# A change to a kernel

A Trainium2 kernel in raw Bass. Each change is traced through the code before it is run; then its result is given, and at the end why.

## The inputs

From the reference program:

~~~python
D_MODEL = 1024
BATCH = 1
SEQ = 512
DEPTH = 2
CHUNK = 64
N_MEM = 256
ROPE_THETA = 10000.0
LN_EPS = 1e-5
POOL_GROUPS = 4
POOL_GROUP_DIM = 128
POOL_WINDOWS = (2, 4, 8, 16)
POOL_WIDTH = POOL_GROUPS * POOL_GROUP_DIM
ATT_HEADS = 8
ATT_HEAD_DIM = 64
ATT_WIDTH = ATT_HEADS * ATT_HEAD_DIM
IDX_HEADS = 8
IDX_HEAD_DIM = 64
TOPK_MAX = 256
Q_BLOCK = 128
MEM_HEADS = 4
MEM_HEAD_DIM = 128
MEM_WIDTH = MEM_HEADS * MEM_HEAD_DIM
N_BRANCH = 3
BRANCH_WIDTH = 512
IN_WIDTHS = (POOL_WIDTH, ATT_WIDTH, ATT_WIDTH, ATT_WIDTH, IDX_HEADS * IDX_HEAD_DIM,
             IDX_HEAD_DIM, IDX_HEADS, MEM_WIDTH, N_BRANCH * D_MODEL)
D_IN = sum(IN_WIDTHS)
N_EXPERTS = 16
N_GROUPS = 4
EXPERTS_PER_GROUP = N_EXPERTS // N_GROUPS
TOP_K_EXPERTS = 2
GROUP_SCORE_TOPK = 2
D_EXPERT = 512
MOE_BLOCK = 128
DN_ALPHA = (2 * DEPTH) ** 0.25
DN_BETA = (8 * DEPTH) ** -0.25
DEPTH_2 = 1
D_MIX = D_MODEL
GDN_HEADS = 4
GDN_HEAD_DIM = 128
GDN_WIDTH = GDN_HEADS * GDN_HEAD_DIM
CONV_WIDTH = 5
def setup_inputs(seed=0):
    out = dict(first_inputs(seed))
    for name, value in second_inputs(seed + 1).items():
        if name != "x":
            out[name + "_2"] = value
    return out
def setup_inputs(seed=0):
    import zlib
    import numpy as np
    out = dict(_drawn_inputs(seed))
    spreads = {}
    factors = {'b_in': 2.771,
     'pool_scale': 7.681,
     'ffn1_norm_2': 6.005,
     'mix_norm_2': 4.627,
     'gdn_norm_w_2': 7.745,
     'q_norm_w_2': 8.0,
     'k_norm_w_2': 8.0,
     'rel_bias_2': 3.894,
     'ffn2_norm_2': 7.851}
    for name, (base, spread) in spreads.items():
        noise = np.random.default_rng([zlib.crc32(name.encode()), seed]).standard_normal(out[name].shape)
        drawn = base * np.exp(spread * noise) if base else spread * noise
        out[name] = jnp.asarray(drawn.astype(out[name].dtype))
    for name, factor in factors.items():
        out[name] = (out[name] * factor).astype(out[name].dtype)
    return out
~~~

## The kernel

This version passes the check below. Parts that the changes do not touch are left out, as marked.

~~~python
import concourse.bass as bass
import concourse.mybir as mybir
from contextlib import ExitStack
F32 = mybir.dt.float32
I32 = mybir.dt.int32
U32 = mybir.dt.uint32
ACT = mybir.ActivationFunctionType
ALU = mybir.AluOpType
AX = mybir.AxisListType
P = 128
S = 512
D = 1024
KC = D // P
NT = S // P
DEPTH = 2
N_MEM = 256
HEADS, HEAD_DIM = 8, 64
# ... lines 18 to 33 left out
D_FF = 2816
FC = D_FF // P
CH = 64
NCH = S // CH
# ... lines 38 to 41 left out
BIG_NEG = -1e30
HALF = S // 2
STEPS = 4
FF_PAIRS = FC
DOWN_CHUNKS = 3
FF_CHUNKS = FF_PAIRS + KC // 2 * DOWN_CHUNKS
FF_SUMS = FF_PAIRS + KC // 2
N_PROD = 7
LOWEST = -3e38
SLOTS, PAIR = 3, 2 * KC * P
LAYER_PAIRS = 39
LAYER_USES = LAYER_PAIRS // SLOTS
# ... lines 54 to 61 left out
G_POOL, G_Q, G_MQ, G_K, G_IQ, G_IK, G_V, G_IW, N_G = 0, 4, 8, 12, 16, 20, 21, 25, 26
MEM_GROUPS, MEM_HEAD = 8, 4
LIN_LAYER = MEM_GROUPS + N_G
ROT_GROUPS = [*range(G_IQ, G_IQ + 4), G_IK, *range(G_Q, G_Q + 4), *range(G_K, G_K + 4)]
N_ROT, ROT_IDX = len(ROT_GROUPS), 5
ORDER = [*range(G_IQ, G_IQ + 4), G_IK, G_IW, *range(G_Q, G_Q + 4), *range(G_K, G_K + 4), *range(G_POOL, G_POOL + 4),
# ... lines 68 to 70 left out
assert P <= N_SEL
H_Q, H_K, H_SQ, H_SK, H_V, H_Z, H_SV, H_AB, N_H = 0, 4, 8, 12, 16, 20, 24, 28, 29
CONV_GROUPS = [*range(H_Q, H_Q + 8), *range(H_V, H_V + 4)]
# ... lines 74 to 79 stand in the diff
OUT_BANKS = (0, 1, 6, 7, 2, 3, 4, 5)
TWO_PI = 6.283185307179586
PI_A, PI_B = 6.28125, 0.0019350051879882812
PI_C = TWO_PI - PI_A - PI_B
ROUND = 12582912.0
def two_blocks(nc, a, out):
    ctx = ExitStack()
    with ctx:
        def sb(name, cols, dt=F32, rows=P):
            return ctx.enter_context(nc.sbuf_tensor(name, [rows, cols], dt))
        def sem(name):
            return ctx.enter_context(nc.semaphore(name))
# ... lines 92 to 94 left out
        streamed = sb("streamed", SLOTS * PAIR)
        ring = [streamed[:, s * PAIR:(s + 1) * PAIR] for s in range(SLOTS)]
        xT = sb("xT", KC * S)
        xtok = sb("xtok", NT * D)
        arena = sb("arena", 30 * S + 13312)
        big, sr = arena[:, 0:30 * S], arena[:, 30 * S:30 * S + 13312]
        am = sb("am", KC * S)
        lnw = sb("lnw", NT * S)
        bias_p, bias_g = sb("bias_p", DEPTH * N_G), sb("bias_g", DEPTH * 24)
# ... lines 104 to 106 left out
        before = sb("before", PER_GROUP * PER_GROUP)
# ... lines 108 to 125 left out
        pb = [ctx.enter_context(nc.psum_tensor(f"pb{i}", [P, S], F32)) for i in range(8)]
# ... lines 127 to 129 left out
        def grp(t, g, n=1, w=S):
            if isinstance(g, int):
                return t[:, g * w:(g + n) * w]
            return t[:, bass.ds(g * w, n * w)]
        def cut(ap, n):
            return ap.rearrange("p (g n) -> p g n", n=n)
        at = [0]
# ... lines 137 to 143 left out
        at_idx = at[0]
        relu2 = [take(S) for _ in range(2)]
# ... lines 146 to 148 left out
        tmp = [take(S) for _ in range(2)]
        pw_b = take(S)
        vtok = grp(big, N_G, 4)
        merged = grp(big, G_K, 8)
        ln_par = lnw[:, :]
        xs, xsT = xT[:, 0:D], xT[:, D:2 * D]
        sil, hid, hT = (am[:, c * FW:(c + 1) * FW] for c in range(3))
        y_last = am[:, 3 * FW:3 * FW + D]
        ysb = [xT[:, 2 * D + s * DW:2 * D + (s + 1) * DW] for s in range(Y_BUFS)]
        assert 2 * D + Y_BUFS * DW <= KC * S and 3 * FW + D <= NT * S
        YG_AT = [SLOT, SLOT + 3 * PAIR, SLOT + 4 * PAIR, SLOT + 5 * PAIR]
        yg = [[arena[:, YG_AT[t] + k * D:YG_AT[t] + (k + 1) * D] for k in range(2)] for t in range(NT)]
        def piece(e, p):
# ... lines 162 to 167 stand in the diff
        w2_relay = sr[:, 13312 - S - RELAY:13312 - S]
        rat = [0]
        def rtile(cols):
            rat[0] += cols
            return rt[:, rat[0] - cols:rat[0]]
        r_score, r_biased, r_rank, r_pick, r_t = (rtile(NT * N_EXP) for _ in range(5))
        r_one, r_u = [rtile(NT * N_EXP) for _ in range(2)], [rtile(NT * N_EXP) for _ in range(2)]
        r_gsum, r_grank, r_nblk, r_end = (rtile(N_EXP) for _ in range(4))
        r_cmp = [sel, sr[:, at[0] - 3 * S:at[0] - S]]
# ... lines 177 to 183 left out
        at[0] = KC * S
# ... lines 185 to 193 left out
        at[0] = 0
        v2 = take(NT * S)
        at[0] = KC * S
# ... lines 197 to 205 left out
        at[0] = 0
        LW = GH * CH
# ... lines 208 to 218 left out
        of, ob = cat[:, 0:4 * S], lnw[:, :]
# ... lines 220 to 224 left out
        w_loaded = [sem(f"weights_loaded{s}") for s in range(SLOTS)]
        slot_free = sem("slot_free")
# ... lines 227 to 229 left out
        vt_ready, vt_copied = sem("v_transposed"), sem("v_copied")
        pool_w_loaded, oh_loaded = sem("pool_w_loaded"), sem("buckets_loaded")
        pool_in, pool_mixed, pool_done = sem("pool_in"), sem("pool_mixed"), sem("pool_done")
        adm_loaded, masks_ready, sparse_done = sem("adm_loaded"), sem("masks_ready"), sem("sparse_done")
        idx_ready, idx_copied, idx_used = sem("idx_ready"), sem("idx_copied"), sem("idx_used")
# ... lines 235 to 241 stand in the diff
        xtr_ready, xT_ready, xT_rest = sem("xtr_ready"), sem("xT_ready"), sem("xT_rest")
        sc_ready, sig_ready, pick_ready, rank_ready, dest_ready, route_ready = (
# ... lines 244 to 259 left out
        prod_ready, prod_read, ff_scaled, ff_silu = sem("products_ready"), sem("products_read"), sem("ff_scaled"), sem("ff_silu")
        w_summed, x_summed, h_summed = sem("weights_summed"), sem("inputs_summed"), sem("hidden_summed")
# ... lines 262 to 298 left out
        def factor(c, g, which, n=1):
            at = (2 * g + which) * (LW // 2)
            return TM[c % 2][:, at:at + n * (LW // 2)]
        def at_chunk(n, r):
            at = n * CH if r == 0 else (NCH - 1 - n) * CH
            return slice(at, at + CH)
# ... lines 305 to 310 left out
        def chunk_steps(c):
            return 3 if c >= FC and (c - FC) % DOWN_CHUNKS == 2 else STEPS
# ... lines 313 to 319 stand in the diff
            return SLOT - (e & 1) * SLOT
        def alone(eng):
            eng.sem_inc(passed, 1)
        block = ctx.enter_context(nc.Block())
        @block.sync
        def _(sp):
            sp.dma_start(memT, a["memT"]).then_inc(mem_loaded, 16)
            def copies_used(s, layers):
                if s < 2:
                    sp.wait_ge(up_ready, 2 * layers * N_BLK + 1 + s)
                else:
                    sp.wait_ge(y_ready, layers * N_BLK + 1)
            for l in range(DEPTH):
                def stream(first, n):
                    with sp.Fori(first, first + n) as i:
                        for s in range(SLOTS):
                            sp.wait_ge(slot_free, l * LAYER_PAIRS + i * SLOTS + s + 1)
                            alone(sp)
                            sp.dma_start(ring[s], a["w_layer"][bass.ds(l * LAYER_PAIRS + i * SLOTS + s, 1)]
                                         .rearrange("a p n -> p (a n)")).then_inc(w_loaded[s], 16)
                for s in range(SLOTS):
                    if l:
                        copies_used(s, l)
                    sp.wait_ge(slot_free, l * LAYER_PAIRS + s + 1)
                    sp.dma_start(ring[s], a["w_layer"][l * LAYER_PAIRS + s]).then_inc(w_loaded[s], 16)
                def load(e, p):
                    sp.dma_start(piece(e, p), a["w_moe"][bass.ds((l * N_EXP + e) * PIECES + p, 1)]
                                 .rearrange("a p n -> p (a n)")).then_inc(expert_loaded[p // 2], 16)
                def arrived(e, m):
                    sp.wait_ge(expert_loaded[m], (l * N_EXP + e + 1) * 32)
                    alone(sp)
                    sp.sem_inc(expert_here[m], 1)
                stream(1, 6)
                sp.wait_ge(att_done, l * NT + NT)
                alone(sp)
# ... lines 355 to 361 stand in the diff
                arrived(0, 0)
                load(1, 0)
# ... lines 364 to 366 left out
                sp.wait_ge(mix_ready, (l + 1) * 8)
                alone(sp)
# ... lines 369 to 372 left out
                sp.wait_ge(route_ready, l + 1)
                alone(sp)
                for e in range(2, N_EXP):
                    end = sp.value_load(blk_tab[0:1, 2 * N_BLK + e - 2:2 * N_BLK + e - 1], min_val=0, max_val=N_BLK)
                    for m in range(3):
                        arrived(e - 1, m)
                        if m < 2:
                            sp.wait_ge(up_ready, l * (2 * N_BLK) + 2 * end + 1 + m)
                        else:
                            sp.wait_ge(y_ready, l * N_BLK + end + 1)
# ... lines 383 to 387 left out
            for s in range(SLOTS):
                copies_used(s, DEPTH)
                sp.wait_ge(slot_free, DEPTH * LAYER_PAIRS + s + 1)
                sp.dma_start(ring[s], a["w_tail"][s]).then_inc(w_loaded[s], 16)
# ... lines 392 to 400 left out
            for j in range(SLOTS, TAIL_PAIRS):
                sp.wait_ge(slot_free, DEPTH * LAYER_PAIRS + j + 1)
                sp.dma_start(cut(ring[j % SLOTS], PAIR // 2), tail_slot(j)).then_inc(w_loaded[j % SLOTS], 16)
            for c in range(4):
                w = KC // 4 * S
                sp.wait_ge(xn_ready, 3 * KC + KC // 4 * (c + 1))
                sp.dma_start(out[:, c * w:(c + 1) * w], xns[3][:, c * w:(c + 1) * w]).then_inc(out_stored, 16)
            sp.wait_ge(out_stored, 4 * 16)
        @block.gpsimd
        def _(pool):
# ... lines 411 to 415 left out
            with pool.Fori(0, N_TILE) as j:
                pool.dma_start(xs_dram[bass.ds(j * P, P), :], zero).then_inc(xs_zeroed, 16)
# ... lines 418 to 429 left out
                last.then_inc(tok_done, 1)
            for l in range(DEPTH):
# ... lines 432 to 438 stand in the diff
                pool.wait_ge(dest_ready, l + 1)
                alone(pool)
                for k in range(2):
                    for t in range(NT):
                        pool.indirect_dma_start(
                            out=xs_dram, out_offset=bass.IndirectOffsetOnAxis(
# ... lines 445 to 459 left out
                pool.dma_start(ln_par, a["ln_par"][bass.ds(2 * l + 1, 1), :].rearrange("a n -> (a n)").partition_broadcast(P)).then_inc(ln_loaded, 16)
# ... lines 461 to 473 left out
                for t in range(NT):
                    for k in range(2):
                        pool.indirect_dma_start(
                            out=yg[t][k], out_offset=None, in_=ys_dram,
                            in_offset=bass.IndirectOffsetOnAxis(
# ... lines 479 to 485 stand in the diff
            pool.wait_ge(rel_copied, 2)
            pool.dma_start(bass.AP(tensor=rel_dram, offset=0, ap=[[P * 1024, HEADS], [1024, P], [1, 2 * S - 1]]), rel_row.unsqueeze(1).to_broadcast([HEADS, P, 2 * S - 1])).then_inc(rel_stored, 16)
            pool.wait_ge(rel_stored, 16)
            pool.dma_start(cut(hank, 896), bass.AP(tensor=rel_dram, offset=P - 1, ap=[[1023, P], [P * 1024, HEADS], [1, 896]])).then_inc(hank_loaded, 16)
# ... lines 490 to 521 left out
            pool.wait_ge(att_done, DEPTH * NT + NT)
# ... lines 523 to 533 left out
        def _(pe):
            mm = nc.tensor.matmul
            def pair(j, l=None, i=0, per=1):
                base = DEPTH * LAYER_USES if l is None else l * LAYER_USES
                pe.wait_ge(w_loaded[j % SLOTS], (base + (j // SLOTS + 1) + i * per) * 16)
                return ring[j % SLOTS]
            def unit(w, u, k):
                return w[:, (u * KC + k) * P:(u * KC + k + 1) * P]
            def linear(w, u, rhs, n, bank, cols=S, norm=None):
                pe.wait_ge(lin_free, n + 1)
                for k in range(KC):
# ... lines 545 to 548 left out
                    if k == 0 and u == 0:
                        last.then_inc(slot_free, 1)
# ... lines 551 to 580 left out
            pe.sem_inc(slot_free, SLOTS - 1)
            pe.sem_inc(xT_rest, 1)
            for ahead in (xT_ready, y_ready, pool_done):
                pe.sem_inc(ahead, 1)
# ... lines 585 to 592 stand in the diff
                    for g in groups:
                        linear(pair(g // 2, l), g % 2, memT, l * LIN_LAYER + g, g % 2, N_MEM)
                if l == 0:
# ... lines 596 to 598 left out
                def rotate(n):
# ... lines 600 to 602 left out
                    mm(pb[2 + n % 4][:], rot, grp(big, ROT_GROUPS[n]), start=True, stop=True).then_inc(rot_ready, 1)
# ... lines 604 to 606 left out
                for p in range(N_G):
# ... lines 608 to 617 left out
                    if p == AT_IW:
                        pe.wait_ge(vt_copied, 3 * l + 1)
# ... lines 620 to 623 left out
                    if p in AT_SCORE:
# ... lines 625 to 628 left out
                        pe.wait_ge(vt_copied, 3 * l + 2)
                        alone(pe)
                        for h in range(HEADS):
# ... lines 632 to 635 left out
                            mm(pb[6 + h % 2][:, 0:keys(b)], big[r:r + 64, (G_IQ + h // 2) * S + b * P:(G_IQ + h // 2) * S + (b + 1) * P],
                               big[r:r + 64, G_IK * S:G_IK * S + keys(b)], start=True, stop=True).then_inc(idx_ready, 1)
# ... lines 638 to 648 left out
                pe.wait_ge(vt_copied, 3 * l + 3)
                pe.wait_ge(pool_w_loaded, 16 * l + 16)
                for g in range(4):
                    pe.wait_ge(pool_in, l * 4 + g + 1)
                    mm(pb[4 + g][:], pw_b[:, g * P:(g + 1) * P], grp(big, G_POOL + g), start=True, stop=True).then_inc(pool_mixed, 1)
# ... lines 654 to 665 left out
                def values(x, pts):
                    b, h = divmod(x, ATT)
                    if h in (0, HEADS) and b:
                        pe.wait_ge(sparse_done if h == 0 else att_done, l * NT + b)
# ... lines 670 to 673 left out
                                       pts[u][:, t * P:(t + 1) * P], start=(t == 0), stop=(t == b)) for u in range(2)]
                        return both
                    h -= HEADS
# ... lines 677 to 707 stand in the diff
                    for k in range(KC):
# ... lines 709 to 715 stand in the diff
                        for x in range(4 * NT):
                            t, k = (x // 4, x % 4) if j else (x % NT, x // NT)
                            last = mm(pb[4 * n + t][:], merged[:, (4 * j + k) * S + t * P:(4 * j + k) * S + (t + 1) * P],
                                      w[:, k * S:(k + 1) * S], start=(j == 0 and k == 0), stop=(j == 1 and k == 3))
                            if x == 0:
                                last.then_inc(slot_free, 1)
# ... lines 722 to 837 left out
            def feed_forward(n):
                xn = xns[2 * n]
                def seven(c, u, low, high, sums, opens, closes, ready):
                    j = FF_FIRST[n] + c
                    steps = chunk_steps(c)
                    w = pair(j)
                    s1, s2, s4 = w_sum[c % 2]
                    def raw(q):
                        at = q // 2 * (PAIR // 2) + q % 2 * steps * P
                        return lambda i: w[:, at + i * P:at + (i + 1) * P]
                    def summed(t):
                        return lambda i: t[:, i * P:(i + 1) * P]
                    for p, (stat, mov) in enumerate((
                            (raw(0), lambda i: low(i, 0)), (raw(1), lambda i: high(i, 0)), (summed(s2), lambda i: sums(i, 1)),
# ... lines 852 to 860 stand in the diff
                            if p == 0 and i == 0:
                                last.then_inc(slot_free, 1)
                        if closes:
                            last.then_inc(prod_ready, 1)
                def x_ready(p, i):
# ... lines 866 to 872 stand in the diff
                for f in range(FC):
                    seven(f, f, x_low, x_high, x_sum, True, True, x_ready if f == 0 else lambda p, i: None)
                    if f == 0:
                        rms(2 * n)
                for q in range(KC // 2):
                    for part in range(DOWN_CHUNKS):
                        i0 = part * STEPS
                        h_low = lambda i, t: grp(big, hidden_pair(i0 + i)[0])[:, t * HALF:(t + 1) * HALF]
                        h_high = lambda i, t: grp(big, hidden_pair(i0 + i)[1])[:, t * HALF:(t + 1) * HALF]
# ... lines 882 to 888 stand in the diff
            pe.wait_ge(xT_rest, 2 * DEPTH + 1)
            feed_forward(0)
            pe.wait_ge(dn_free, KC)
            for g in range(N_H):
                linear(pair(34 + g // 2), g % 2, xns[1], DEPTH * LIN_LAYER + g, g % 2, norm=1 if g == 0 else None)
# ... lines 894 to 933 left out
            def values2(x, pts):
                b, h = divmod(x, HEADS)
                if h == 0 and b >= 2:
                    pe.wait_ge(att_done, DEPTH * NT + b - 1)
# ... lines 938 to 1122 left out
        def _(act):
            fn = nc.scalar.activation
            def heads(n0, count, width, buf_p, buf_pT, result=None):
                for step in range(count + 2):
                    if step < count:
                        h = step
                        act.wait_ge(lg_masked, n0 + h + 1)
                        fn(buf_p[h % 4][:, 0:width(h)], buf_p[h % 4][:, 0:width(h)], ACT.Exp, scale=-1.0,
                           bias=stat[:, 8 + h % 4:9 + h % 4], accum_out=stat[:, 16 + h % 4:17 + h % 4]).then_inc(exp_done, 1)
# ... lines 1132 to 1171 left out
            for l in range(DEPTH):
                def memory(l, groups):
                    for n in groups:
                        act.wait_ge(lin_ready, l * LIN_LAYER + n + 1)
                        dst = mk if n < 4 else mvf
                        fn(dst[:, n % 4 * N_MEM:(n % 4 + 1) * N_MEM], pb[n % 2][:, 0:N_MEM], ACT.Copy).then_inc(lin_free, 1)
# ... lines 1178 to 1182 left out
                for p in range(N_G):
                    act.wait_ge(lin_ready, L0 + p + 1)
                    fn(grp(big, ORDER[p]), pb[p % 2][:], ACT.Identity, bias=bias_p[:, bass.ds(l * N_G + ORDER[p], 1)]).then_inc(lin_free, 1)
                    if p == AT_MV:
# ... lines 1187 to 1190 left out
                        last.then_inc(vt_copied, 1)
                    if p == AT_IW:
                        act.wait_ge(vt_ready, 3 * l + 2)
                        fn(iw_tok[:, :], pb[6][:, 0:NT * 8], ACT.Copy, scale=float(HEADS ** -0.5 * HEAD_DIM ** -0.5)).then_inc(vt_copied, 1)
                    if p in AT_SCORE:
                        for h in range(HEADS):
# ... lines 1197 to 1202 left out
                            fn(relu2[h % 2][:, 0:w], pb[6 + h % 2][:, 0:w], ACT.Relu).then_inc(idx_copied, 1)
                    if p == AT_VT:
# ... lines 1205 to 1208 left out
                        last.then_inc(vt_copied, 1)
                for g in range(4):
                    act.wait_ge(pool_mixed, l * 4 + g + 1)
                    last = fn(grp(big, G_POOL + g), pb[4 + g][:], ACT.Copy, scale=pool_scale[:, bass.ds(l * 4 + g, 1)])
                last.then_inc(pool_done, 1)
                act.drain()
                def result(x):
                    b, h = divmod(x, ATT)
                    if h in (HEADS - 1, ATT - 1):
                        act.wait_ge(pv_ready, l * NT * ATT + x + 1)
                        alone(act)
                        g, bank, done = (G_Q, 4, sparse_done) if h < HEADS else (G_MQ, 5, att_done)
# ... lines 1221 to 1232 stand in the diff
                fn(r_score, pb[4][:, 0:NT * N_EXP], ACT.Sigmoid).then_inc(sig_ready, 1)
                def relay_w1(b, e):
                    act.wait_ge(expert_here[0], l * N_EXP + e + 1)
                    alone(act)
                    fn(cut(w1_relay, D_EXP - FW), cut(arena[:, bass.ds(slot_of(e), KC * D_EXP)], D_EXP)[:, :, FW:D_EXP], ACT.Copy).then_inc(w1_relayed, 1)
# ... lines 1238 to 1247 left out
                def copy_hT(b):
                    act.wait_ge(ht_ready, l * N_BLK + b + 1)
                    alone(act)
                    fn(hT, pb[6][:, 0:FW], ACT.Copy).then_inc(hT_ready, 1)
                def copy_y(b):
# ... lines 1253 to 1263 left out
                    fn(ysb[b % Y_BUFS], pb[2 + b % 2][:, 0:DW], ACT.Copy).then_inc(y_copied, 1)
# ... lines 1265 to 1269 left out
                for b in range(N_BLK):
# ... lines 1271 to 1275 left out
                    if b == 0:
                        act.wait_ge(last_turned, l + 1)
                        fn(last_selT, pb[7][:], ACT.Copy).then_inc(last_copied, 1)
# ... lines 1279 to 1346 left out
            def tile(n, r):
                at = n * S if r == 0 else (NCH - 1 - n) * S
# ... lines 1349 to 1410 left out
        def _(dve):
# ... lines 1412 to 1474 left out
            for l in range(DEPTH):
# ... lines 1476 to 1487 left out
                dve.wait_ge(vt_copied, 3 * l + 2)
# ... lines 1489 to 1514 left out
                for g in range(4):
# ... lines 1516 to 1526 left out
                    v.scalar_tensor_tensor(out=x[:, 16:S], in0=src[:, 16:S], scalar=1.0 / w, in1=x[:, 16:S], op0=ALU.mult, op1=ALU.subtract)
# ... lines 1528 to 1530 left out
                def prepare(x, low):
                    b, h = divmod(x, ATT)
                    bank = pb[LOGIT_BANKS[x % 4]]
                    if h < HEADS:
                        w = keys(b)
# ... lines 1536 to 1555 stand in the diff
                for n in range(2):
                    for t in range(NT):
                        dve.wait_ge(mix_ready, l * 2 * NT + n * NT + t + 1)
# ... lines 1559 to 1767 left out
            def weight_sums(n, c):
# ... lines 1769 to 1774 left out
                a11, a12, a21, a22 = (w[:, g * (PAIR // 2) + k * cols:g * (PAIR // 2) + (k + 1) * cols] for g in range(2) for k in range(2))
                s1, s2, s4 = (t[:, 0:cols] for t in w_sum[c % 2])
# ... lines 1777 to 1782 left out
            def input_sums(n):
                x = cut(xns[2 * n], S)
                b11, b12 = (x[:, 0:STEPS, t * HALF:(t + 1) * HALF] for t in range(2))
                b21, b22 = (x[:, STEPS:KC, t * HALF:(t + 1) * HALF] for t in range(2))
                t1, t2, t3, t4 = (cut(x_sums[:, t * STEPS * HALF:(t + 1) * STEPS * HALF], HALF) for t in range(4))
# ... lines 1788 to 1793 left out
            def hidden_sums(i):
                b1, b2 = (grp(big, f) for f in hidden_pair(i))
                t1, t2, t3, t4 = (act_sums[i][:, t * HALF:(t + 1) * HALF] for t in range(4))
# ... lines 1797 to 1802 left out
            def recombine(n, u, one, two):
                bank = [pb[p][:, 0:HALF] for p in range(N_PROD)]
                p1, u2, u3 = run
# ... lines 1806 to 1953 left out
            def prepare2(x, low):
                b, h = divmod(x, HEADS)
                at = h * 896 + (NT - 1 - b) * P
# ... lines 1957 to 2104 left out
def _constants():
# ... lines 2106 to 2109 left out
    half = i % HEAD_DIM < HEAD_DIM // 2
# ... lines 2111 to 2117 left out
    lnw = np.where(count > 0, np.log(np.maximum(count, 1)), BIG_NEG)
# ... lines 2119 to 2134 left out
def _layout(a):
# ... lines 2136 to 2139 left out
    def unit(w):
        return w.reshape(-1, P, w.shape[1]).transpose(1, 0, 2).reshape(P, -1)
# ... lines 2142 to 2148 left out
    def in_columns(w):
        pool, q, k, v, iq, ik, iw, mq, gates = np.split(w, cuts, axis=-1)
# ... lines 2151 to 2156 left out
    for l in range(DEPTH):
        main, gates = in_columns(a["w_in"][l])
# ... lines 2159 to 2213 left out
~~~

## The check

Each version is built for the chip and then run in the instruction-level simulator with its race detector on. The run must end, and the outputs must be finite and agree with the reference within bounds. A version can fail by a data race, a semaphore race, a deadlock, NaN or inf, wrong values, a read of memory that it has not written, or a refusal by the build. The simulator fills memory that was never written with NaN and refuses most reads of bytes that still belong to an earlier tile.

## Change 1, to the kernel above

~~~diff
--- before.py
+++ after.py
@@ -74,6 +74,8 @@
 N_NORM = 16
 V_AT = [18, 20, 22, 24]
 ATT = HEADS + MEM_HEADS
+MIXED = 3 * KC // 2
+PRODS, READS, W_SUMS, X_SUMS, H_SUMS = DEPTH * MIXED * 14, DEPTH * MIXED * 8, DEPTH * MIXED * 3, DEPTH, DEPTH * 3
 def keys(b):
     return (b + 1) * P
 LOGIT_BANKS = (0, 1, 6, 7)
@@ -162,6 +164,13 @@
             at = (0 if e % 2 else SLOT) + p * PAIR
             return arena[:, at:at + PAIR]
         assert at[0] == 2 * SLOT - 30 * S + S
+        gate_sums, br_sums = sr[:, at_idx:at_idx + 3 * S], sr[:, at_idx + 3 * S:at_idx + 3 * S + 3 * HALF]
+        br_out = sr[:, at_idx + 3 * S + 3 * HALF:at_idx + 3 * S + 7 * HALF]
+        firsts = [sr[:, at_idx + 3 * S + c * HALF:at_idx + 3 * S + (c + 1) * HALF] for c in (7, 8)]
+        partial = [sr[:, at[0] + (8 + c) * HALF:at[0] + (9 + c) * HALF] for c in range(6)]
+        gates = [am[:, c * 2 * S:(c + 1) * 2 * S] for c in range(2)]
+        xT_sums = [sr[:, at[0] + c * 4 * HALF:at[0] + (c + 1) * 4 * HALF] for c in range(2)] + [big[:, G_IK * S + c * 4 * HALF:G_IK * S + (c + 1) * 4 * HALF] for c in range(2)]
+        br_xs = [lnw[:, c * 2 * HALF:(c + 1) * 2 * HALF] for c in range(4)]
         rt = take(1024)
         sel, sel_b, last_sel, last_b, last_selT = (take(S) for _ in range(5))
         w1_relay, w3_relay = streamed[:, 0:RELAY], streamed[:, RELAY:2 * RELAY]
@@ -235,7 +244,7 @@
         lg_ready, lg_masked, exp_done, p_ready = sem("logits_ready"), sem("logits_masked"), sem("exp_done"), sem("p_ready")
         tr_ready, pT_ready, pv_ready, att_done = sem("p_transposed"), sem("pT_ready"), sem("pv_ready"), sem("att_done")
         merged_ready = sem("merged_ready")
-        gate_ready, gate_free, br_ready, br_free = sem("gate_ready"), sem("gate_free"), sem("br_ready"), sem("br_free")
+        first_copied, gate_done = sem("first_products_copied"), sem("gates_done")
         mix_ready = sem("mix_ready")
         ln_loaded, var_ready, std_ready, shift_ready = sem("ln_loaded"), sem("var_ready"), sem("std_ready"), sem("shift_ready")
         normed, tok_done = sem("rows_normed"), sem("rows_scaled")
@@ -313,7 +322,16 @@
         def hidden_pair(i):
             return (2 * STEPS * (i // STEPS) + i % STEPS, 2 * STEPS * (i // STEPS) + i % STEPS + (3 if i >= 2 * STEPS else STEPS))
         def products(n, u):
-            return (n * FF_SUMS + u) * N_PROD
+            return PRODS + (n * FF_SUMS + u) * N_PROD
+        def products_read(n, u):
+            return READS + (n * FF_SUMS + u) * N_PROD
+        def gate_op(l, i):
+            n, q = divmod(i, KC // 2)
+            u = (0, 3, 6, 9)[q]
+            return l * MIXED + i, [17 + 6 * n + v // 2 for v in (u, u + 1, (2, 5, 8, 11)[q])], [v % 2 for v in (u, u + 1, (2, 5, 8, 11)[q])]
+        def quarters(half, v):
+            at = half * (PAIR // 2)
+            return [v[:, at + c * S:at + (c + 1) * S] for c in range(2)]
         def block_expert(eng, b):
             return eng.value_load(blk_tab[0:1, N_BLK + b:N_BLK + b + 1], min_val=0, max_val=N_EXP - 1)
         def slot_of(e):
@@ -355,7 +373,7 @@
                 for p in range(3):
                     load(0, p)
                 stream(7, 6)
-                sp.wait_ge(merged_ready, (l + 1) * 24)
+                sp.wait_ge(merged_ready, (l + 1) * MIXED)
                 alone(sp)
                 for p in range(3, PIECES):
                     load(0, p)
@@ -432,7 +450,7 @@
                 pool.dma_start(adm, a["adm"]).then_inc(adm_loaded, 16)
                 pool.wait_ge(pool_done, l + 1)
                 pool.dma_start(cut(pw_b, P), a["pool_w"][bass.ds(l * 4, 4)].rearrange("g c e -> c g e")).then_inc(pool_w_loaded, 16)
-                pool.wait_ge(att_done, l * NT + NT)
+                pool.wait_ge(merged_ready, (l + 1) * MIXED)
                 pool.dma_start(ln_par, a["ln_par"][bass.ds(2 * l, 1), :].rearrange("a n -> (a n)").partition_broadcast(P)).then_inc(ln_loaded, 16)
                 scale_rows(2 * l)
                 pool.wait_ge(tok_done, 2 * l + 2)
@@ -479,7 +497,7 @@
                                 ap=dest[:, k * NT + t:k * NT + t + 1].bitcast(U32), axis=0)).then_inc(y_back[t], 16)
                 scale_rows(2 * l + 1)
             pool.wait_ge(prod_ready, products(0, FF_SUMS))
-            pool.wait_ge(prod_read, products(0, FF_SUMS))
+            pool.wait_ge(prod_read, products_read(0, FF_SUMS))
             pool.dma_start(rel_oh, a["rel_oh"]).then_inc(oh_loaded, 16)
             pool.dma_start(log_count[:, 0:S], a["lnw"][P - 1, (NT - 1) * S:NT * S].partition_broadcast(HEADS)).then_inc(oh_loaded, 16)
             pool.dma_start(log_count[:, S:2 * S - 1], a["lnw"][0, 1:S].partition_broadcast(HEADS)).then_inc(oh_loaded, 16)
@@ -585,8 +603,6 @@
             pe.sem_inc(up_ready, 2)
             pe.sem_inc(y_copied, 2)
             pe.sem_inc(lin_free, 2)
-            pe.sem_inc(gate_free, 2)
-            pe.sem_inc(br_free, 2)
             pe.wait_ge(mem_loaded, 16)
             for l in range(DEPTH):
                 def memory(l, groups):
@@ -677,31 +693,76 @@
                     return [[mm(pb[5][:, (h + u) * P:(h + u + 1) * P], mv[:, t * S + (h + u) * P:t * S + (h + u + 1) * P],
                                 pts[u][:, t * P:(t + 1) * P], start=(t == 0), stop=(t == 1)) for t in range(2)][1] for u in range(2)]
                 heads(l * NT * ATT, NT * ATT, logits, values, lambda x: x // ATT + 1 if x % ATT < HEADS else N_MEM // P, lg, pT)
-                pe.wait_ge(att_done, l * NT + NT)
-                alone(pe)
-                with pe.Fori(0, 3) as n:
-                    for q in range(2):
-                        for d in range(4):
-                            c = (l * 3 + n) * 8 + 4 * q + d
-                            u6 = 3 * (d // 2) + d % 2
-                            j = 17 + 3 * q + u6 // 2
-                            w = pair(j, l, n, 2)
-                            pe.wait_ge(gate_free, c + 1)
-                            for k in range(KC):
-                                last = mm(pb[2 + d % 2][:], unit(w, u6 % 2, k), grp(xT, k), start=(k == 0), stop=(k == KC - 1))
-                                if k == 0 and u6 % 2 == 0:
-                                    last.then_inc(slot_free, 1)
-                            last.then_inc(gate_ready, 1)
-                            if d % 2:
-                                ub = 3 * (d // 2) + 2
-                                w = pair(17 + 3 * q + ub // 2, l, n, 2)
-                                for e in range(2):
-                                    pe.wait_ge(br_free, c + e)
-                                    for k in range(4):
-                                        last = mm(pb[4 + e][:], unit(w, ub % 2, e * 4 + k), grp(big, n * 4 + k), start=(k == 0), stop=(k == 3))
-                                        if k == 0 and e == 0 and ub % 2 == 0:
-                                            last.then_inc(slot_free, 1)
-                                    last.then_inc(br_ready, 1)
+                def gate_products(i):
+                    o, (j0, j1, _), (v0, v1, _) = gate_op(l, i)
+                    (a11, a12), (a21, a22) = quarters(v0, pair(j0, l)), quarters(v1, pair(j1, l))
+                    s1, s2, s4 = (gate_sums[:, c * S:(c + 1) * S] for c in range(3))
+                    part = lambda k, t: lambda c: xT[:, (STEPS * k + c) * S + t * HALF:(STEPS * k + c) * S + (t + 1) * HALF]
+                    added = lambda t: lambda c: xT_sums[t][:, c * HALF:(c + 1) * HALF]
+                    def product(bank, half, w, x):
+                        for c in range(STEPS):
+                            last = mm(pb[bank][:, half * HALF:(half + 1) * HALF], w[:, c * P:(c + 1) * P], x(c), start=(c == 0), stop=(c == STEPS - 1))
+                            if bank == half == c == 0 and (i % 2 == 0 or v1 == 0):
+                                last.then_inc(slot_free, 1)
+                        last.then_inc(prod_ready, 1)
+                    def bank_free(p):
+                        if o:
+                            pe.wait_ge(prod_read, 8 * (o - 1) + p + 1)
+                    bank_free(0)
+                    product(0, 0, a11, part(0, 0))
+                    product(0, 1, a12, part(1, 0))
+                    pe.wait_ge(w_summed, 3 * o + 1)
+                    alone(pe)
+                    pe.wait_ge(x_summed, l + 1)
+                    alone(pe)
+                    bank_free(1)
+                    product(1, 0, s2, added(1))
+                    pe.wait_ge(w_summed, 3 * o + 2)
+                    product(1, 1, a21, added(2))
+                    bank_free(2)
+                    product(6, 0, s1, added(0))
+                    product(6, 1, s4, part(1, 1))
+                    bank_free(3)
+                    product(7, 0, a22, added(3))
+                def br_products(i):
+                    o, (_, _, j), (_, _, v) = gate_op(l, i)
+                    n = i // (KC // 2)
+                    w = pair(j, l)
+                    a11, a12, a21, a22 = (w[:, v * (PAIR // 2) + c * HALF:v * (PAIR // 2) + (c + 1) * HALF] for c in range(4))
+                    s1, s2, s4 = (br_sums[:, c * HALF:(c + 1) * HALF] for c in range(3))
+                    part = lambda k, t: lambda c: big[:, (4 * n + 2 * k + c) * S + t * HALF:(4 * n + 2 * k + c) * S + (t + 1) * HALF]
+                    added = lambda t: lambda c: br_xs[t][:, c * HALF:(c + 1) * HALF]
+                    def product(bank, half, w, x):
+                        for c in range(2):
+                            last = mm(pb[bank][:, half * HALF:(half + 1) * HALF], w[:, c * P:(c + 1) * P], x(c), start=(c == 0), stop=(c == 1))
+                            if bank == 2 and half == c == v == 0:
+                                last.then_inc(slot_free, 1)
+                        last.then_inc(prod_ready, 1)
+                    def bank_free(p):
+                        if o:
+                            pe.wait_ge(prod_read, 8 * (o - 1) + 4 + p + 1)
+                    if i == 0:
+                        pe.wait_ge(att_done, l * NT + NT)
+                        alone(pe)
+                    bank_free(0)
+                    product(2, 0, a11, part(0, 0))
+                    product(2, 1, a12, part(1, 0))
+                    pe.wait_ge(w_summed, 3 * o + 3)
+                    alone(pe)
+                    if i % (KC // 2) == 0:
+                        pe.wait_ge(h_summed, 3 * l + n + 1)
+                        alone(pe)
+                    bank_free(1)
+                    product(3, 0, s2, added(1))
+                    product(3, 1, a21, added(2))
+                    bank_free(2)
+                    product(4, 0, s1, added(0))
+                    product(4, 1, s4, part(1, 1))
+                    bank_free(3)
+                    product(5, 0, a22, added(3))
+                for i in range(MIXED):
+                    gate_products(i)
+                    br_products(i)
                 def route_tile(t):
                     pe.wait_ge(xT_ready, 2 * l * KC + 2 * (t + 1) + 1)
                     alone(pe)
@@ -709,7 +770,7 @@
                         last = mm(pb[4][:, t * N_EXP:(t + 1) * N_EXP], xT[:, k * S + t * P:k * S + (t + 1) * P],
                                   w_router[:, k * N_EXP:(k + 1) * N_EXP], start=(k == 0), stop=(k == KC - 1))
                     return last
-                pe.wait_ge(merged_ready, (l + 1) * 24)
+                pe.wait_ge(merged_ready, (l + 1) * MIXED)
                 for n in range(2):
                     for j in range(2):
                         w = pair(35 + 2 * n + j, l)
@@ -852,9 +913,9 @@
                             (raw(2), lambda i: sums(i, 2)), (summed(s1), lambda i: sums(i, 0)), (summed(s4), lambda i: high(i, 1)),
                             (raw(3), lambda i: sums(i, 3)))):
                         if opens and n + u:
-                            pe.wait_ge(prod_read, products(n, u - 1) + p + 1)
+                            pe.wait_ge(prod_read, products_read(n, u - 1) + p + 1)
                         if p == 2:
-                            pe.wait_ge(w_summed, n * FF_CHUNKS + c + 1)
+                            pe.wait_ge(w_summed, W_SUMS + n * FF_CHUNKS + c + 1)
                         for i in range(steps):
                             ready(p, i)
                             last = mm(pb[p][:, 0:HALF], stat(i), mov(i), start=(opens and i == 0), stop=(closes and i == steps - 1))
@@ -866,7 +927,7 @@
                     if p < 2:
                         pe.wait_ge(xn_ready, 2 * n * KC + 4 * p + i + 1)
                     elif i == 0 and p in (2, 3, 4, 6):
-                        pe.wait_ge(x_summed, 4 * n + (2, 3, 1, 0, 4)[p - 2])
+                        pe.wait_ge(x_summed, X_SUMS + 4 * n + (2, 3, 1, 0, 4)[p - 2])
                 x_low = lambda i, t: xn[:, i * S + t * HALF:i * S + (t + 1) * HALF]
                 x_high = lambda i, t: xn[:, (STEPS + i) * S + t * HALF:(STEPS + i) * S + (t + 1) * HALF]
                 x_sum = lambda i, t: x_sums[:, (t * STEPS + i) * HALF:(t * STEPS + i + 1) * HALF]
@@ -882,7 +943,7 @@
                         h_sum = lambda i, t: act_sums[i0 + i][:, t * HALF:(t + 1) * HALF]
                         def h_ready(p, i):
                             if p == 0 and q == 0:
-                                pe.wait_ge(h_summed, n * (FC // 2) + i0 + i + 1)
+                                pe.wait_ge(h_summed, H_SUMS + n * (FC // 2) + i0 + i + 1)
                         seven(FC + q * DOWN_CHUNKS + part, FC + q, h_low, h_high, h_sum,
                               part == 0, part == DOWN_CHUNKS - 1, h_ready)
             pe.wait_ge(xT_ready, 4 * KC + 1)
@@ -1221,12 +1282,17 @@
                         fn(cut(grp(big, g, 4), S)[:, :, b * P:(b + 1) * P], cut(pb[bank][:], P), ACT.Copy).then_inc(done, 1)
                 heads(l * NT * ATT, NT * ATT, lambda x: keys(x // ATT) if x % ATT < HEADS else N_MEM,
                       lg, pT, result)
-                with act.Fori(0, 12) as i:
-                    for u in range(2):
-                        c = l * 24 + i * 2 + u
-                        act.wait_ge(gate_ready, c + 1)
-                        act.wait_ge(br_free, c + 1)
-                        fn(relu2[u], pb[2 + u][:], ACT.Sigmoid, bias=bias_g[:, bass.ds(c, 1)]).then_inc(gate_free, 1)
+                for i in range(MIXED):
+                    o, out_g = l * MIXED + i, gates[i % 2]
+                    bias = [bias_g[:, 2 * o + c:2 * o + c + 1] for c in range(2)]
+                    act.wait_ge(prod_ready, 2 * N_PROD * o + 2)
+                    fn(firsts[0], pb[0][:, 0:HALF], ACT.Copy).then_inc(first_copied, 1)
+                    act.wait_ge(prod_ready, 2 * N_PROD * o + N_PROD + 2)
+                    fn(firsts[1], pb[2][:, 0:HALF], ACT.Copy).then_inc(first_copied, 1)
+                    act.wait_ge(prod_read, 8 * o + 4)
+                    for c in range(2):
+                        last = fn(out_g[:, c * S:(c + 1) * S], out_g[:, c * S:(c + 1) * S], ACT.Sigmoid, bias=bias[c])
+                    last.then_inc(gate_done, 1)
                 norm_rows(2 * l)
                 fn(primed, ones[:, 0:1], ACT.Sigmoid)
                 act.wait_ge(sc_ready, l + 1)
@@ -1536,20 +1602,109 @@
                         return v.tensor_tensor_reduce(out=lg[x % 4][:, 0:w], in0=bank[:, 0:w], in1=adm[:, b * S:b * S + w], scale=-HEAD_DIM ** -0.5,
                                                       scalar=-LOWEST, op0=ALU.add, op1=ALU.min, accum_out=low)
                     return v.tensor_scalar(lg[x % 4][:, 0:N_MEM], bank[:, 0:N_MEM], -MEM_DIM ** -0.5, None, ALU.mult, ALU.min, accum_out=low)
+                x = cut(xT[:, :], S)
+                b11, b12 = (x[:, 0:STEPS, t * HALF:(t + 1) * HALF] for t in range(2))
+                b21, b22 = (x[:, STEPS:KC, t * HALF:(t + 1) * HALF] for t in range(2))
+                t1, t2, t3, t4 = (cut(t, HALF) for t in xT_sums)
+                v.tensor_tensor(t1, b12, b11, ALU.subtract)
+                dve.drain()
+                v.tensor_tensor(t2, b22, t1, ALU.subtract)
+                dve.wait_ge(vt_copied, 3 * l + 3)
+                v.tensor_tensor(t3, b22, b12, ALU.subtract)
+                dve.drain()
+                v.tensor_tensor(t4, b21, t2, ALU.subtract).then_inc(x_summed, 1)
                 heads(l * NT * ATT, NT * ATT, prepare, lambda x: keys(x // ATT) if x % ATT < HEADS else N_MEM, lg)
+                def slot_here(j):
+                    dve.wait_ge(w_loaded[j % SLOTS], (l * LAYER_USES + j // SLOTS + 1) * 16)
+                    alone(dve)
+                    return ring[j % SLOTS]
+                def gate_weights(i, part):
+                    o, (j0, j1, _), (v0, v1, _) = gate_op(l, i)
+                    s1, s2, s4 = (gate_sums[:, c * S:(c + 1) * S] for c in range(3))
+                    if part == 0:
+                        slot_here(j0)
+                        slot_here(j1)
+                    (a11, a12), (a21, a22) = quarters(v0, ring[j0 % SLOTS]), quarters(v1, ring[j1 % SLOTS])
+                    if part == 0:
+                        v.tensor_tensor(s1, a21, a22, ALU.add)
+                        dve.drain()
+                        v.tensor_tensor(s2, s1, a11, ALU.subtract).then_inc(w_summed, 1)
+                    else:
+                        v.tensor_tensor(a21, a11, a21, ALU.subtract)
+                        v.tensor_tensor(s4, a12, s2, ALU.subtract).then_inc(w_summed, 1)
+                def br_weights(i):
+                    o, (_, _, j), (_, _, half) = gate_op(l, i)
+                    w = slot_here(j)
+                    a11, a12, a21, a22 = (w[:, half * (PAIR // 2) + c * HALF:half * (PAIR // 2) + (c + 1) * HALF] for c in range(4))
+                    s1, s2, s4 = (br_sums[:, c * HALF:(c + 1) * HALF] for c in range(3))
+                    v.tensor_tensor(s1, a21, a22, ALU.add)
+                    dve.drain()
+                    v.tensor_tensor(s2, s1, a11, ALU.subtract)
+                    v.tensor_tensor(a21, a11, a21, ALU.subtract)
+                    dve.drain()
+                    v.tensor_tensor(s4, a12, s2, ALU.subtract).then_inc(w_summed, 1)
+                def br_inputs(n):
+                    x = cut(grp(big, 4 * n, 4), S)
+                    b11, b12 = (x[:, 0:2, t * HALF:(t + 1) * HALF] for t in range(2))
+                    b21, b22 = (x[:, 2:4, t * HALF:(t + 1) * HALF] for t in range(2))
+                    t1, t2, t3, t4 = (cut(t, HALF) for t in br_xs)
+                    v.tensor_tensor(t1, b12, b11, ALU.subtract)
+                    v.tensor_tensor(t3, b22, b12, ALU.subtract)
+                    dve.drain()
+                    v.tensor_tensor(t2, b22, t1, ALU.subtract)
+                    dve.drain()
+                    v.tensor_tensor(t4, b21, t2, ALU.subtract).then_inc(h_summed, 1)
+                def lower_sums(m, p1, banks, parts, out):
+                    u2, u3, _ = parts
+                    dve.wait_ge(first_copied, m + 1)
+                    v.tensor_tensor(out[:, 0:HALF], p1, pb[banks[0]][:, HALF:S], ALU.add).then_inc(prod_read, 1)
+                    dve.wait_ge(prod_ready, N_PROD * m + 4)
+                    v.tensor_tensor(u2, p1, pb[banks[1]][:, 0:HALF], ALU.add)
+                    dve.drain()
+                    v.tensor_tensor(u3, u2, pb[banks[1]][:, HALF:S], ALU.add).then_inc(prod_read, 1)
+                def upper_sums(m, banks, parts, out):
+                    u2, u3, u5 = parts
+                    dve.wait_ge(prod_ready, N_PROD * m + 6)
+                    v.tensor_tensor(u5, u2, pb[banks[2]][:, 0:HALF], ALU.add)
+                    v.tensor_tensor(out[:, 3 * HALF:], u3, pb[banks[2]][:, 0:HALF], ALU.add)
+                    dve.drain()
+                    v.tensor_tensor(out[:, HALF:S], u5, pb[banks[2]][:, HALF:S], ALU.add).then_inc(prod_read, 1)
+                def last_sum(m, banks, parts, out):
+                    dve.wait_ge(prod_ready, N_PROD * m + 7)
+                    v.tensor_tensor(out[:, S:3 * HALF], parts[1], pb[banks[3]][:, 0:HALF], ALU.add).then_inc(prod_read, 1)
+                gate_weights(0, 0)
+                dve.drain()
+                gate_weights(0, 1)
                 dve.wait_ge(att_done, l * NT + NT)
-                v.memset(merged, 0.0)
-                dve.drain()
-                with dve.Fori(0, 3) as n:
-                    for d in range(8):
-                        c = (l * 3 + n) * 8 + d
-                        dve.wait_ge(br_ready, c + 1)
-                        dve.wait_ge(gate_free, c + 3)
-                        v.tensor_tensor(tmp[d % 2], pb[4 + d % 2][:], relu2[d % 2], ALU.mult).then_inc(br_free, 1)
+                alone(dve)
+                G, B = ((0, 1, 6, 7), partial[0:3]), ((2, 3, 4, 5), partial[3:6])
+                for i in range(MIXED):
+                    o, (n, q) = l * MIXED + i, divmod(i, KC // 2)
+                    g = gates[i % 2]
+                    lower_sums(2 * o, firsts[0], *G, g)
+                    if q == 0:
+                        br_inputs(n)
+                    br_weights(i)
+                    upper_sums(2 * o, *G, g)
+                    if i + 1 < MIXED:
+                        gate_weights(i + 1, 0)
+                    dve.drain()
+                    last_sum(2 * o, *G, g)
+                    if i + 1 < MIXED:
+                        gate_weights(i + 1, 1)
+                    lower_sums(2 * o + 1, firsts[1], *B, br_out)
+                    dve.drain()
+                    upper_sums(2 * o + 1, *B, br_out)
+                    last_sum(2 * o + 1, *B, br_out)
+                    dve.drain()
+                    m = grp(merged, 2 * q, 2)
+                    dve.wait_ge(gate_done, o + 1)
+                    last = v.tensor_tensor(br_out if n else m, br_out, g, ALU.mult)
+                    dve.drain()
+                    if n:
+                        last = v.tensor_tensor(m, m, br_out, ALU.add)
                         dve.drain()
-                        m = merged[:, d * S:(d + 1) * S]
-                        v.tensor_tensor(m, m, tmp[d % 2], ALU.add).then_inc(merged_ready, 1)
-                    dve.drain()
+                    last.then_inc(merged_ready, 1)
                 dve.wait_ge(xtok_loaded, 16)
                 dve.wait_ge(tok_done, 2 * l + 1)
                 alone(dve)
~~~

### Trace

1. The hunks in order:
   - Constants: `MIXED` = 12, with offsets PRODS, READS, W_SUMS, X_SUMS and H_SUMS.
   - New views on `sr`, `am`, `big` and `lnw`.
   - `first_copied` and `gate_done` replace the gate and branch semaphores.
   - Helpers `gate_op`, `quarters` and `products_read`.
   - SP and Pool wait on `merged_ready` at `(l+1)*MIXED`. Pool's `ln_par` load moves behind it.
   - PE: `gate_products` (banks 0, 1, 6, 7) and `br_products` (banks 2 to 5) replace the loop. New `slot_free` increments.
   - The feed-forward waits gain offsets.
   - ACT: copies into `firsts`, then sigmoid in place.
   - DVE: weight sums, input sums, recombination and merge.

2. Counts. Each op makes 7 gate and 7 branch products, so `prod_ready` rises 14 per op, and PRODS = 2\*12\*14 = 336. `prod_read` rises 2+1+1 for the gate and the same for the branch, 8 per op; READS = 192. `w_summed` rises 3 per op, W_SUMS = 72. `x_summed` rises once per layer and `h_summed` three times. The offsets agree with the emitters.

3. Which pairs does `gate_op` use? For n=0:
   - i=0: units 0, 1 (pair 17), branch unit 2 (pair 18 half 0).
   - i=1: units 3 (pair 18 half 1) and 4 (pair 19 half 0), branch unit 5 (pair 19 half 1).
   - i=2: units 6, 7 (pair 20), branch unit 8 (pair 21 half 0).
   - i=3: units 9 (pair 21 half 1) and 10 (pair 22 half 0), branch 11 (pair 22 half 1).
   For n=2, i=11 ends at pair 17+12+5 = 34, and the mix starts at 35. The pairs are complete.

4. What does `slot_free` permit? PE starts it with `pe.sem_inc(slot_free, SLOTS - 1)`, that is 2. SP waits for `l*LAYER_PAIRS + j + 1` before loading pair j. Each pair gives one increment, so pair j in layer 0 needs the increments of pairs 0 to j-2. It lands in slot j % 3, over pair j-3. The increment named for pair j-2 must therefore come after every read of pair j-3. In the removed loop it sat on the first matmul of units in ascending order, so that held.

5. Even steps. At i=0 the gate's first matmul increments for pair 17. The branch's first matmul (`bank == 2 and half == c == v == 0`) increments for pair 18, which frees pair 17 for pair 20. Could DVE or PE still read pair 17? PE has waited for `w_summed` 3o+2 before `product(1, 1, a21...)`, and that follows `s4`, DVE's last read. PE's own reads are earlier matmuls, which the Trainium skill's TensorE page states complete in program order. Closed.

6. Odd steps. At i=1 the halves are v0=1, v1=0, so the condition `bank == half == c == 0 and (i % 2 == 0 or v1 == 0)` holds. It holds on the first matmul of `product(0, 0, a11, ...)`. That matmul reads `a11` from pair 18, yet its increment is the one for pair 19. `slot_free` goes to 2 + 20 = 22 when it completes.
   SP's wait for pair 21 is 21 + 1 = 22, in `stream(7, 6)`. SP's preceding `att_done` wait has been met, because PE itself passed it in `br_products(0)`. The load of pair 21 goes to slot 0, and 18 % 3 = 0: it overwrites pair 18.

7. Does any other line hold that load back until pair 18 is finished? After the increment PE still has c=1..3 of `a11` and all four matmuls of `product(0, 1, a12, ...)`, reading pair 18 half 1. DVE also reads `a11` and `a12` in `gate_weights(1, 0)` and `gate_weights(1, 1)`. The first matmul waits for loaded pairs and `bank_free(0)`, which is `prod_read` 1, and not for `w_summed` 5. SP waits on nothing but `slot_free`, and the three expert loads carry no wait. So the DMA write and these reads are unordered. The matmuls after the increment are behind it on PE, and nothing sends their completion to SP.

8. Other trips: i=3 frees pair 21 early for pair 24, at the first matmul reading pair 21 half 1. i=11 increments for pair 34 while pair 33 is being read, and pair 36 may overwrite it. The fault repeats on all six odd steps in each layer.

9. `firsts[1]`. DVE's branch `lower_sums` reads p1 twice. Its first read increments `prod_read` to 8o+5, and the second, `u2`, follows a wait. PE's next branch `bank_free(0)` needs only 8o+5, and two products later ACT copies into `firsts[1]` anew. ACT waited only for the gate's 8o+4. Nothing orders `u2` before that copy, so this is a second, narrower window. For `firsts[0]`, ACT's wait on `8*o + 4` covers both reads; closed.

10. PSUM handover. Bank 0 first gets gate products after `heads`. The last logits must be masked, exponentiated and transposed before PE's last value products; the `heads` body is left out, so that stays unresolved. Banks 2 to 5 follow `att_done`. Within an op, ACT reads bank 0 after both its halves are counted, and DVE reads the other half only after `first_copied`. No PE write to that bank comes before `prod_read`. Closed.

11. Hang? DVE's `gate_weights(2, 0)` needs pair 20, whose load needs pair 18's increment, already given at i=0. `br_weights(2)` needs pair 21, released at i=1. `gate_weights(3, 0)` needs pair 22, released by gate 2's first matmul. That matmul waits on `prod_read` 9, from step 1's first gate sum. `gate_weights(4, 0)` needs pair 23, released by branch 2. No cycle appears.

12. Operands. The new DVE sums take one PSUM tensor and one SBUF tensor at most, and the Trainium skill's PSUM page permits one PSUM input. Matmul outputs are 256 fp32, half a bank, and each group is finished before the next half begins. Legal. `ln_par` aliases `lnw`, which holds `br_xs`; moving its load behind `merged_ready` covers the last read.

13. Weighing: step 6 is present in every layer on every schedule, as the release is given by PE's first read in the odd step of the slot it releases. Step 9 is a possible second window. Both are unordered accesses to SBUF. Wrong values could follow, but the race detector should report the weight slot first. The forecast is a data race on slot 0 of `streamed`, between the load of pair 21 and the reads of pair 18.

Verdict before the run: it fails with a data race (chance of passing: 7 in 100).

### Result

The version failed with a data race.

~~~text
RaceCondition: Single-core race (core 0)
WRITE(streamed) without proper synchronization with prior op READ(streamed) which is PE instruction #657, but this WRITE is only synchronized with PE instructions through #656. The current op is SDMA packets on HWDGE queue of SP (qSPDynamicHW) engines 0,1,2,3,4,5,6,7,8,9,10,11,12,13,14,15 (#25 on engine 0).
Prior Instruction I-3446 :  PE Matmult out=[dt.float32@pb0_set:[[512, 128], [1, 256]]] in=[dt.float32@xT_set+512:[[4096, 128], [1, 256]], dt.float32@streamed_set+1152:[[6144, 128], [1, 128]]] start_tensor_calc=False stop_tensor_calc=False tile_size=(128, 128) tile_position=(0, 0) 
Current Instruction I-115 :  SP DMACopy out=[dt.float32@streamed_set:[[6144, 128], [1, 2048]], R64[SP_bcreg0_lo:SP_bcreg0_hi]] in=[dt.float32@in_w_layer_set:R[SP_tmp_113][[2048, 128], [1, 2048]], R64[SP_bcreg0_lo:SP_bcreg0_hi]] queue=qSPDynamicHW mode=Copy oob_is_err=True cce_op=AluOpType.bypass single_packet=False ant_dge_precooked=True  update:S[weights_loaded0]+=16
~~~

## Trying a fix

Step 6 found it: PE #656 releases pair 19, and #657 still reads `streamed` at 1152, the c=1 block of `a11` in pair 18, while SP loads pair 21 there. The release belongs on the first `a21` matmul. Step 9's `firsts[1]` window is mended too.

~~~diff
--- before.py
+++ after.py
@@ -703,5 +703,5 @@
                         for c in range(STEPS):
                             last = mm(pb[bank][:, half * HALF:(half + 1) * HALF], w[:, c * P:(c + 1) * P], x(c), start=(c == 0), stop=(c == STEPS - 1))
-                            if bank == half == c == 0 and (i % 2 == 0 or v1 == 0):
+                            if c == 0 and (bank, half) == ((1, 1) if v1 == 0 else (0, 0)):
                                 last.then_inc(slot_free, 1)
                         last.then_inc(prod_ready, 1)
@@ -1288,4 +1288,6 @@
                     act.wait_ge(prod_ready, 2 * N_PROD * o + 2)
                     fn(firsts[0], pb[0][:, 0:HALF], ACT.Copy).then_inc(first_copied, 1)
+                    if o:
+                        act.wait_ge(prod_read, 8 * o - 2)
                     act.wait_ge(prod_ready, 2 * N_PROD * o + N_PROD + 2)
                     fn(firsts[1], pb[2][:, 0:HALF], ACT.Copy).then_inc(first_copied, 1)
~~~

The moved release follows PE's reads of the older pair and the wait for `w_summed` 3o+2, hence DVE's reads. Its number per step is unchanged. DVE needs pair 21 only in `br_weights(2)`, so no cycle appears. ACT now waits for the previous branch's `u3`, which DVE reaches without the new copy. The remaining risk is a hidden race in the new views, whose left-out neighbours cannot be checked. Chance of passing: 77 in 100.

The patched version passed the check.

The pass confirms that the build and the simulator accept both hunks together; the patched version was not run on a chip. The moved release cures the shown race. No run tested the `firsts[1]` wait alone, and it gives up ACT copying ahead of the previous `u3`. The forecast's "DVE needs pair 21 only in `br_weights(2)`" is false: `gate_weights(3, 0)` reads pair 21 half 1 too. The absence of a cycle stands. The phrase "PE #656 releases pair 19" is also wrong: #656 gives the increment named for pair 19, and the slot that it frees is the one that holds pair 18.

## Why change 1 failed

The rule comes from the code: an increment that releases a slot must follow the slot's last reader, unless another wait of the loader covers that reader. The removed loop kept it by taking its units in ascending order. A chip is exposed too, since by the Trainium skill's Trainium Architecture page the engines synchronize only through semaphores, and none of SP's waits before this load covers those reads; whether timing would spare it is not run.

The trace in hindsight. The trace's forecast was right. Steps 6 and 7 decided it, and both hold. Step 9's second window also recounts: `u2` reads `firsts[1]` after `prod_read` 8o+5, and the next copy needs no more than that. The failing run stopped earlier, so it was not shown. The patched version closes it: from the second op on, ACT waits for `prod_read` 8 * o - 2, the previous op's sixth increment, which follows `u2`. Step 12 is wrong that the new DVE sums take at most one SBUF tensor: the weight and input sums, such as `v.tensor_tensor(s1, a21, a22, ALU.add)`, take two SBUF tensors and none from PSUM. None of the sums takes two PSUM tensors, so the permission it draws from the PSUM rule stands. Step 10 left the first PSUM handover open because the `heads` body is left out; the pass settles that for the simulator only.

To carry over. When a change reorders the reads of ring slots, find for each "slot free" increment the slot it actually releases, and check that every reader of that slot, on every engine, is ordered before the next load of that slot, through that increment or through another wait of the loader; do this for units that straddle two slots in particular.
